# A change to a kernel

A Trainium2 kernel in Tile. Each change is traced through the code before it is run; then its result is given, and at the end why.

## The inputs

From the reference program:

~~~python
D_MODEL = 1024
BATCH = 1
SEQ = 2048
DEPTH = 1
GRID_W = 64
CTX_LEN = 256
HEAD_DIM = 64
EPS = 1e-6
A_WIDTH = D_MODEL // 4
A_HEADS = A_WIDTH // HEAD_DIM
A_CHUNK = 128
B_WIDTH = D_MODEL // 2
B_HEADS = B_WIDTH // HEAD_DIM
B_KV_HEADS = 2
B_GROUP = B_HEADS // B_KV_HEADS
B_KV_WIDTH = B_KV_HEADS * HEAD_DIM
Q_BLOCK = 128
ROPE_AXIS_DIM = HEAD_DIM // 2
ROPE_BASE = 10000.0
C_WIDTH = D_MODEL // 4
C_HEADS = C_WIDTH // HEAD_DIM
C_CHUNK = 64
MIX_WIDTH = A_WIDTH + B_WIDTH + C_WIDTH
OFF_B = 2 * A_WIDTH
OFF_KV = OFF_B + B_WIDTH
OFF_C = OFF_KV + 2 * B_KV_WIDTH
OFF_G = OFF_C + 4 * C_WIDTH
IN_WIDTH = OFF_G + C_WIDTH
N_GROUPS = 4
EXPERTS_PER_GROUP = 8
N_EXPERTS = N_GROUPS * EXPERTS_PER_GROUP
TOP_K = 2
D_FF_EXPERT = D_MODEL // 2
MOE_BLOCK = 128
kernel_name = 'hybrid_dit_gmlp_gqa_hgrn2_hmoe'
_drawn_inputs = setup_inputs
def setup_inputs(seed: int = 0) -> dict:
    key = jax.random.key(seed)
    ks = jax.random.split(key, 24)
    nrm = lambda k, shape, scale: jax.random.normal(k, shape, jnp.float32) * scale
    return {
        'x': nrm(ks[0], (BATCH, SEQ, D_MODEL), 1.0),
        'c': nrm(ks[1], (BATCH, D_MODEL), 1.0),
        'ctx': nrm(ks[2], (BATCH, CTX_LEN, D_MODEL), 1.0),
        'c_ctx': nrm(ks[3], (D_MODEL,), 1.0),
        'w_mod': nrm(ks[4], (DEPTH, D_MODEL, 6 * D_MODEL), 0.5 * D_MODEL ** -0.5),
        'b_mod': nrm(ks[5], (DEPTH, 6 * D_MODEL), 0.02),
        'norm1_w': 1.0 + nrm(ks[6], (DEPTH, D_MODEL), 0.02),
        'w_in': nrm(ks[7], (DEPTH, D_MODEL, IN_WIDTH), D_MODEL ** -0.5),
        'w_s': nrm(ks[8], (DEPTH, A_HEADS, A_CHUNK, A_CHUNK), A_CHUNK ** -0.5),
        'b_s': 1.0 + nrm(ks[9], (DEPTH, A_HEADS, A_CHUNK), 0.02),
        'q_norm_w': 1.0 + nrm(ks[10], (DEPTH, HEAD_DIM), 0.02),
        'k_norm_w': 1.0 + nrm(ks[11], (DEPTH, HEAD_DIM), 0.02),
        'hgrn_lb_logits': nrm(ks[12], (DEPTH, 2, C_WIDTH), 1.0),
        'hgrn_norm_w': 1.0 + nrm(ks[13], (DEPTH, HEAD_DIM), 0.02),
        'w_out': nrm(ks[14], (DEPTH, MIX_WIDTH, D_MODEL), MIX_WIDTH ** -0.5),
        'norm2_w': 1.0 + nrm(ks[15], (DEPTH, D_MODEL), 0.02),
        'w_grp': nrm(ks[16], (DEPTH, D_MODEL, N_GROUPS), D_MODEL ** -0.5),
        'b_grp': nrm(ks[17], (DEPTH, N_GROUPS), 0.01),
        'w_exp': nrm(ks[18], (DEPTH, D_MODEL, N_EXPERTS), D_MODEL ** -0.5),
        'b_exp': nrm(ks[19], (DEPTH, N_EXPERTS), 0.01),
        'w1': nrm(ks[20], (DEPTH, N_EXPERTS, D_MODEL, D_FF_EXPERT), D_MODEL ** -0.5),
        'w3': nrm(ks[21], (DEPTH, N_EXPERTS, D_MODEL, D_FF_EXPERT), D_MODEL ** -0.5),
        'w2': nrm(ks[22], (DEPTH, N_EXPERTS, D_FF_EXPERT, D_MODEL), D_FF_EXPERT ** -0.5),
    }
def setup_inputs(seed=0):
    import zlib
    import numpy as np
    out = dict(_drawn_inputs(seed))
    spreads = {}
    factors = {'ctx': 8.0,
     'c_ctx': 5.46,
     'norm1_w': 7.859,
     'b_s': 8.0,
     'q_norm_w': 8.0,
     'k_norm_w': 8.0,
     'hgrn_norm_w': 8.0,
     'norm2_w': 4.704,
     'b_grp': 25.05,
     'b_exp': 23.276}
    for name, (base, spread) in spreads.items():
        noise = np.random.default_rng([zlib.crc32(name.encode()), seed]).standard_normal(out[name].shape)
        drawn = base * np.exp(spread * noise) if base else spread * noise
        out[name] = __import__('jax').numpy.asarray(drawn.astype(out[name].dtype))
    for name, factor in factors.items():
        out[name] = (out[name] * factor).astype(out[name].dtype)
    return out
~~~

## The kernel

This version passes the check below. Parts that the changes do not touch are left out, as marked.

~~~python
import math
from contextlib import ExitStack
import numpy as np
import concourse.bass as bass
import concourse.tile as tile
from concourse import mybir
from concourse._compat import with_exitstack
F32 = mybir.dt.float32
F32R = mybir.dt.float32r
F16 = mybir.dt.float16
I32 = mybir.dt.int32
U8 = mybir.dt.uint8
AF = mybir.ActivationFunctionType
OP = mybir.AluOpType
# ... lines 15 to 17 left out
P = 128
D = 1024
KT = D // P
CTX = 256
SEQ = 2048
NT = (CTX + SEQ) // P
NC = CTX // P
EPS = 1e-6
ENGINES = {getattr(mybir.EngineType, e) for e in ("PE", "Activation", "DVE", "Pool")}
LV = 7
E_ = 32
UP = 4096.0
CAP = 2560
CAPS = [6] + [5] * 3 + [4] * 3 + [3] * 4 + [2] * 10 + [1] * 11
def weave(*gens):
    done = [0] * len(gens)
    live = set(range(len(gens)))
# ... lines 35 to 51 left out
        for _, fn in due:
# ... lines 53 to 56 left out
class Kern:
    def __init__(self, tc, a, scr):
        self.tc, self.nc, self.a, self.scr = tc, tc.nc, a, scr
    def split(self, hi, lo, src, hi_eng=None):
        nc = self.nc
        if hi_eng is None:
            nc.scalar.activation(hi, src, AF.Copy)
        else:
            hi_eng.tensor_copy(hi, src)
        nc.vector.tensor_tensor(lo, src, hi, op=OP.subtract)
    def mm3(self, out, l, r, start, stop):
        mm = self.nc.tensor.matmul
        mm(out, l[0], r[0], start=start, stop=False)
        mm(out, l[0], r[1], start=False, stop=False)
        mm(out, l[1], r[0], start=False, stop=stop)
    def mod(self):
        nc, tc, a, per = self.nc, self.tc, self.a, self.per
        self.mod_d = self.scr("mod_d", [2, 6 * D])
# ... lines 75 to 89 left out
    def mod_gen(self, wp, tag, bufs, r):
# ... lines 91 to 103 left out
        for k in range(KT):
            if k == 0 and not r:
                ps = self.ps.tile([P, 512], F32, name="mod_ps", tag=self.mod_tag[0], bufs=self.mod_tag[1])
            for hf in range(2):
# ... lines 108 to 110 left out
                ws = [w] if hf == 0 else ws + [w]
# ... lines 112 to 136 left out
        nc.gpsimd.tensor_tensor(out, out, self.mhalf.to_broadcast(list(out.shape)), op=OP.pow)
# ... lines 138 to 140 left out
        ps = self.ps.tile([P, 512], F32, name="ps_r", tag="pt", bufs=2)
# ... lines 142 to 181 left out
    def load_w(self, c0, cols, k0, ks, hi, lo, st, tag, bufs):
        nc = self.nc
        src = self.a["w_in"].rearrange("(k p) c -> p k c", p=P)
        w = st.tile([P, ks, cols], F32, name="wst", tag=tag, bufs=bufs)
        nc.sync.dma_start(w, src[:, k0:k0 + ks, c0:c0 + cols])
        def split(n=2 if ks * cols > 1024 else 1):
            for i in range(n):
                s, d = (slice(o + i * ks // n, o + (i + 1) * ks // n) for o in (0, k0))
                self.split(hi[:, d], lo[:, d], w[:, s])
                yield
        return split()
    def hgrn1(self):
# ... lines 194 to 199 left out
        with ExitStack() as es:
            cst = es.enter_context(tc.tile_pool(name="s1ac", bufs=1, reuse_waits="tile"))
# ... lines 202 to 224 left out
            seq = list(range(1, n)) + [0]
# ... lines 226 to 299 left out
    def stage_w(self, pool, hp):
        self.wA = {}
        self.wst = []
        src = self.a["w_in"].rearrange("(k p) c -> p k c", p=P)
# ... lines 304 to 337 left out
    def hgrn_proj(self, c, pool, H, X):
        nc, ps = self.nc, self.ps
# ... lines 340 to 349 left out
        F = pool.tile([P, 4, 256], F32, name="F")
# ... lines 351 to 358 left out
        def gates(g, pz):
# ... lines 360 to 363 left out
            def scale():
# ... lines 365 to 398 left out
        def values(i, pv):
            def act():
                nc.scalar.activation(V[:, i], pv[:, :256], AF.Copy)
                if not ctx:
                    sg = pool.tile([P, 256], F32, name="sgg", tag="t1k")
                    nc.scalar.activation(sg, pv[:, 256:], AF.Sigmoid)
                    def gate():
# ... lines 406 to 421 left out
    def hgrn_levels(self, c, pool, X):
        nc, ps = self.nc, self.ps
        msk = self.hcst[3]
        ctx = c == 0
        F, K, V = X["F"], X["K"], X["V"]
        Q, As = X.get("Q"), X.get("A")
        lo, up = slice(0, 64), slice(64, 128)
        T = [F.rearrange("p h t -> p (h t)")]
        pair = lambda y, b: y.rearrange("p h (n s b) -> p (h n) s b", s=2, b=b)
        def keys(l):
            b = 1 << l
            k, t = pair(K, b), T[l].rearrange("p (n s) -> p n s", s=2)
            nb = t.shape[1]
# ... lines 435 to 453 left out
        def queries(l):
            b = 1 << l
            q, t = pair(Q, b), T[l].rearrange("p (n s) -> p n s", s=2)
            nb = t.shape[1]
# ... lines 458 to 510 left out
    def hgrn2(self, pool):
        nc, ps, a = self.nc, self.ps, self.a
# ... lines 513 to 520 left out
        for _ in range(self.UL):
# ... lines 522 to 536 left out
        def front(n):
            rows = slice(n * P, (n + 1) * P)
# ... lines 539 to 564 left out
        def gate(n):
# ... lines 566 to 575 left out
    def second(self):
# ... lines 577 to 582 left out
        with ExitStack() as es:
            cst = es.enter_context(tc.tile_pool(name="s1bc", bufs=1, reuse_waits="tile"))
# ... lines 585 to 589 left out
            order = list(range(NT))
            what = {i: "k" if i < NC else "qk" if i in late else "qak" for i in order}
            F, H, S, Q, KX, M = {}, {}, {}, {}, {}, {}
            def load(i):
                hf = fp.tile([P, KT, P], F32, name="hf", bufs=2)
                nc.sync.dma_start(hf, self.h_d[i])
                cs = endp.tile([P, 2, 64], F32, name="csn", bufs=2)
# ... lines 597 to 601 left out
            ws = cst.tile([P, 4, P], F32, name="ws")
# ... lines 603 to 614 left out
            def parts(i):
                hf, cs = F.pop(i)
# ... lines 617 to 622 left out
            def stage_a(i, p, tb):
                r = pool.tile([P, 14], F32, name="r14", bufs=3)
                st = S[i] = dict(r=r, tb=tb)
                if "q" in p:
                    sq = st["sq"] = pool.tile([P, 8, 64], F32, name="sq", bufs=2)
                    st["q"] = p["q"].rearrange("p (h d) -> p h d", d=64)
                    nc.scalar.activation(sq, st["q"], AF.Square)
                    nc.vector.tensor_reduce(r[:, :8], sq, axis=AX.X, op=OP.add)
                if "a" in p:
                    gl = st["gl"] = endp.tile([P, 8, 64], F32, name="gl", bufs=2)
                    nc.scalar.activation(gl, p["a"].rearrange("p (h d) -> p h d", d=64), AF.Gelu_apprx_tanh)
                if "k" in p:
                    sk = st["sk"] = pool.tile([P, 2, 64], F32, name="sk", bufs=2)
                    pk = p["k"]
                    st["k"] = pk[:, :128].rearrange("p (h d) -> p h d", d=64)
                    nc.scalar.activation(sk, st["k"], AF.Square)
                    nc.vector.tensor_reduce(r[:, 8:10], sk, axis=AX.X, op=OP.add)
                if "a" in p:
                    sv = endp.tile([P, 4, 64], F32, name="sv", bufs=1)
                    nc.scalar.activation(sv, gl[:, 4:8], AF.Square)
                    nc.vector.tensor_reduce(r[:, 10:14], sv, axis=AX.X, op=OP.add)
                s = slice(0 if "q" in p else 8 if "k" in p else 10, 14 if "a" in p else 10)
                self.powm(r[:, s], r[:, s], 64)
                if "k" in p:
                    vv = self.VV[:, i].rearrange("p (g s) d -> p s g d", s=2)
                    v = pk[:, 128:].rearrange("p (g d) -> p g d", d=64)
                    nc.scalar.activation(vv[:, 0], v, AF.Copy)
                    nc.vector.tensor_tensor(vv[:, 1], v, vv[:, 0], op=OP.subtract)
                    nc.gpsimd.tensor_scalar(self.V16[:, i], vv[:, 0], -65504.0, 65504.0, op0=OP.max, op1=OP.min)
# ... lines 652 to 659 left out
            def stage_b(i):
                st = S.pop(i)
                tb, r = st["tb"], st["r"]
                bc = lambda a, b: r[:, a:b, None].to_broadcast([P, b - a, 64])
                if "k" in st:
                    k = KX[i] = pool.tile([P, 2, 64], F32, name="kt", bufs=2)
                    nc.vector.tensor_tensor(k, st["k"], bc(8, 10), op=OP.mult)
                    if i < NC:
                        nc.gpsimd.tensor_tensor(k, k, wn[:, 1, None].to_broadcast([P, 2, 64]), op=OP.mult)
                if "q" in st:
                    q = Q[i] = midp.tile([P, 8, 64], F32, name="qtm", bufs=2)
                    nc.vector.tensor_tensor(q, st["q"], bc(0, 8), op=OP.mult)
                if "gl" in st:
                    gl = M[i] = st["gl"]
                    nc.gpsimd.tensor_tensor(gl[:, 4:8], gl[:, 4:8], bc(10, 14), op=OP.mult)
                if "q" in st:
                    rope(q, q, st["sq"], tb, 0, 8)
                    rope(k, k, st["sk"], tb, 1, 2)
            def put_q(i):
                q, n = Q.pop(i), i - NC
                pt = ps.tile([P, 4, P], F32, name="pqt", tag="pt", bufs=2)
# ... lines 681 to 685 left out
            def put_k(i):
                kx = KX.pop(i)
                pt = ps.tile([64, 2, P], F32, name="pkt", tag="pt", bufs=2)
# ... lines 689 to 739 left out
            def first():
# ... lines 741 to 747 left out
    QB = 512
    SHIFT = 8.0 * math.log(16.0)
    def load_q(self, b, h, pool, tag, bufs):
        qf = pool.tile([P, self.QB], F32, name="qf", tag=tag, bufs=bufs)
        src = self.qT_d[h // 2, (h % 2) * 64:(h % 2) * 64 + 64, b * self.QB:(b + 1) * self.QB]
# ... lines 753 to 755 left out
    def prep(self, h, qf, pool, qp, n, pt):
# ... lines 757 to 764 left out
        kk = self.k2[:, g].rearrange("p n t -> p (n t)")
# ... lines 766 to 774 left out
        nc.vector.tensor_reduce(nm, mx, axis=AX.X, op=OP.max, negate=True)
# ... lines 776 to 790 left out
    LA, NB, NF, PL, SL = 5, 8, 6, 8, 2
    def attention(self):
# ... lines 793 to 795 left out
        with ExitStack() as es:
            pool = es.enter_context(tc.tile_pool(name="att", bufs=2, reuse_waits="tile"))
            ps = es.enter_context(tc.tile_pool(name="attps", bufs=2, space=PSUM, reuse_waits="tile"))
            cst = es.enter_context(tc.tile_pool(name="attc", bufs=1, reuse_waits="tile"))
# ... lines 800 to 814 left out
            def scores(b, h, j, q, p):
# ... lines 816 to 820 left out
                pf = pool.tile([P, QB], F32, name="pf", bufs=self.NF)
# ... lines 822 to 872 left out
            for n, (b, h) in enumerate(todo):
                p, more = [], n + 2 < len(todo)
                for j in range(NT):
# ... lines 876 to 880 left out
                    if j == NT - 2 and more:
                        nxt = start(n + 2, qf)
# ... lines 883 to 896 left out
    def put_yT(self, y, k0, n, pool):
        nc = self.nc
        pt = self.ps.tile([P, 2, P], F32, name="pyt", tag="pa", bufs=2)
# ... lines 900 to 922 left out
    def out_router(self):
# ... lines 924 to 926 left out
        with ExitStack() as es:
            cst = es.enter_context(tc.tile_pool(name="s3c", bufs=1, reuse_waits="tile"))
# ... lines 929 to 931 left out
            cs = dict(g1=g1)
            w = self.wO
            N = SEQ // P
            Y, X, L, R = {}, {}, {}, {}
            Y[0] = self.Y0
            for n in range(N + 2):
# ... lines 938 to 954 left out
                if n - 1 in X:
                    R[n - 1] = self.logits(n - 1, pool, ps, X.pop(n - 1), cs)
                if n < N:
                    X[n] = self.out_post(n, pool, po, cs)
            self.ranks(pool, ps, cs["ones"], cs["Mc"])
    def out_consts(self, cst, pool, cs):
# ... lines 961 to 964 left out
        n2 = cst.tile([P, D], F32, name="n2")
        nc.sync.dma_start(n2, a["n2"].to_broadcast([P, D]))
# ... lines 967 to 970 left out
        nc.sync.dma_start(br, a["b_r"].to_broadcast([P, 36]))
# ... lines 972 to 977 left out
        eoff = cst.tile([P, E_], F32, name="eoff")
        nc.vector.tensor_scalar(eoff, self.iota, float(CAP), None, op0=OP.mult)
        Mc = cst.tile([P, E_], F32, name="Mc")
        nc.gpsimd.memset(Mc, 0.0)
        dat = cst.tile([P, SEQ // P, 2, 2], I32, name="dat")
        for k in range(2):
            nc.gpsimd.iota(dat[:, :, k, 0], pattern=[[P, SEQ // P]], base=0, channel_multiplier=1)
        z = pool.tile([P, D], F32, name="xtok", tag="xtok")
# ... lines 986 to 988 left out
        cs.update(A2=A2, B2=B2, wr=wr, br=br, tri=tri, ones=ones, im=im, eoff=eoff, Mc=Mc, dat=dat)
    def out_load(self, n, rd, yt, yh, yl):
# ... lines 991 to 993 left out
        for i in range(2):
            nc.sync.dma_start(rd[64 * i:64 * i + 64], self.rden_d[b].rearrange("(k i) t -> i k t", i=2)[i:i + 1, :, c:c + P]
                              .to_broadcast([64, 4, P]))
        nc.gpsimd.tensor_tensor(yt[:, 2:6], yt[:, 2:6], rd, op=OP.mult)
        self.split(yh, yl, yt)
        return yh, yl
    def out_post(self, n, pool, po, cs):
        nc, a = self.nc, self.a
        rows = slice(n * P, (n + 1) * P)
        x = pool.tile([P, D], F32, name="xtok", tag="xtok")
        nc.sync.dma_start(x, a["x_tok"][CTX + n * P:CTX + (n + 1) * P, :])
        xn = pool.tile([P, D], F32, name="xn")
        nc.vector.tensor_tensor(xn, po.rearrange("p a b -> p (a b)"), cs["g1"], op=OP.mult)
        nc.gpsimd.tensor_tensor(xn, xn, x, op=OP.add)
        nc.sync.dma_start(a["out"][rows], xn)
        r = pool.tile([P, 1], F32, name="r2")
        nc.scalar.activation(x, xn, AF.Square, accum_out=r)
        self.powm(r, r, D)
        h2 = pool.tile([P, D], F32, name="h2")
        nc.vector.scalar_tensor_tensor(h2, xn, r, cs["A2"], op0=OP.mult, op1=OP.mult)
        nc.gpsimd.tensor_tensor(h2, h2, cs["B2"], op=OP.add)
        nc.sync.dma_start(self.h2_d[rows], h2)
        return h2
    def logits(self, n, pool, ps, h2, cs):
        nc = self.nc
        ht = pool.tile([P, KT, P], F32, name="h2T", bufs=1)
        for hf in range(2):
            pt = ps.tile([P, 4, P], F32, name="pht")
            for k in range(4):
                c = 4 * hf + k
                nc.tensor.transpose(pt[:, k], h2[:, c * P:(c + 1) * P], self.ident)
            nc.scalar.activation(ht[:, 4 * hf:4 * hf + 4], pt, AF.Copy)
        pl = ps.tile([P, 128], F32, name="plg")
        lg = pl[:, :36]
        for k in range(KT):
            nc.tensor.matmul(lg, ht[:, k], cs["wr"][:, k], start=(k == 0), stop=(k == KT - 1))
        return self.route(n, pool, lg, cs) + (pl,)
    def first_max(self, pool, v, m, n, im, name):
# ... lines 1032 to 1035 left out
        nc.vector.tensor_reduce(i, e, axis=AX.X, op=OP.min)
        nc.vector.tensor_scalar(e, im[:, :n], i, None, op0=OP.is_equal)
        return e
    def route(self, n, pool, lgp, cs):
        nc = self.nc
        V = nc.vector
        T = lambda s, nm: pool.tile([P] + s, F32, name=nm)
        lg = T([36], "lg")
        V.tensor_tensor(lg, lgp, cs["br"], op=OP.add)
        im = cs["im"]
        gm, ngm = T([1], "gm"), T([1], "ngm")
        V.tensor_reduce(gm, lg[:, :4], axis=AX.X, op=OP.max)
# ... lines 1048 to 1053 left out
        V.tensor_tensor(em, lg[:, 4:].rearrange("p (g e) -> p g e", g=4),
                        og[:, :, None].to_broadcast([P, 4, 8]), op=OP.mult)
        ei = T([8], "ei")
        V.tensor_reduce(ei, em.rearrange("p g e -> p e g"), axis=AX.X, op=OP.add)
        v1, v2 = T([1], "v1"), T([1], "v2")
        V.tensor_reduce(v1, ei, axis=AX.X, op=OP.max)
        o1 = self.first_max(pool, ei, v1, 8, im, "o1")
        V.scalar_tensor_tensor(ei, o1, -3.0e38, ei, op0=OP.mult, op1=OP.add)
        V.tensor_reduce(v2, ei, axis=AX.X, op=OP.max)
# ... lines 1063 to 1068 left out
        dat = cs["dat"]
# ... lines 1070 to 1073 left out
        for k, o in enumerate((o1, o2)):
            V.tensor_tensor(M[:, k], og[:, :, None].to_broadcast([P, 4, 8]),
                            o[:, None, :].to_broadcast([P, 4, 8]), op=OP.mult)
        Mv = M.rearrange("p k g e -> p k (g e)")
        Ms = T([E_], "Ms")
        V.tensor_tensor(Ms, Mv[:, 0], Mv[:, 1], op=OP.add)
        return Mv, Ms
    def route_slots(self, n, pool, ps, cs, Mv, Ms, pl):
        nc = self.nc
        V = nc.vector
        T = lambda s, nm: pool.tile([P] + s, F32, name=nm)
        dat = cs["dat"]
        pre = pl[:, 64:64 + E_]
        nc.tensor.matmul(pre, cs["tri"], Ms, start=True, stop=False)
        nc.tensor.matmul(pre, cs["ones"], cs["Mc"], start=False, stop=True)
        V.tensor_tensor(cs["Mc"], cs["Mc"], Ms, op=OP.add)
        S = T([E_], "S")
        V.tensor_tensor(S, pre, cs["eoff"], op=OP.add)
        sl = T([2], "sl")
        j = T([E_], "junk")
        for k in range(2):
            V.scalar_tensor_tensor(j, S, 1.0, Mv[:, k], op0=OP.mult, op1=OP.mult, accum_out=sl[:, k:k + 1])
        si = pool.tile([P, 2], I32, name="si")
        V.tensor_copy(si, sl)
        for k in range(2):
            nc.gpsimd.indirect_dma_start(
                out=self.tab_d, out_offset=bass.IndirectOffsetOnAxis(ap=si[:, k:k + 1], axis=0),
                in_=dat[:, n, k], in_offset=None)
    def table_init(self, pool):
        nc = self.nc
        self.tab_d = self.scr("tab_d", [E_ * CAP, 2], I32)
        t = pool.tile([P, P, 2], I32, name="tinit", tag="t1k")
        nc.gpsimd.memset(t, 0)
        nc.gpsimd.iota(t[:, :, 0], pattern=[[1, P]], base=SEQ, channel_multiplier=0)
        n = E_ * CAP // P // P
# ... lines 1109 to 1111 left out
    def ranks(self, pool, ps, ones, Mc):
# ... lines 1113 to 1115 left out
        nc.tensor.matmul(c[:, :E_], ones, Mc, start=True, stop=True)
        nc.tensor.matmul(c[:E_, 64:65], Mc, ones[:, 0:1], start=True, stop=True)
        T = lambda s, nm: pool.tile([E_] + s, F32, name=nm, bufs=1)
        cr, cc = T([E_], "cr"), T([1], "cc")
        V.tensor_copy(cr, c[:E_, :E_])
        V.tensor_copy(cc, c[:E_, 64:65])
        lt = T([E_], "lt32")
        nc.sync.dma_start(lt, self.a["lt"])
        g, e, rk = T([E_], "g32"), T([E_], "e32"), T([1], "rk")
# ... lines 1125 to 1127 left out
        V.tensor_reduce(rk, g, axis=AX.X, op=OP.add)
        V.tensor_scalar(e, self.iota[:E_], rk, None, op0=OP.is_equal)
        ic = T([1], "ic")
        nc.gpsimd.iota(ic, pattern=[[0, 1]], base=0, channel_multiplier=1, allow_small_or_imprecise_dtypes=True)
        pp = ps.tile([P, 128], F32, name="pperm", tag="plg")
        nc.tensor.matmul(pp[0:1, :E_], ic, e, start=True, stop=True)
        V.tensor_copy(self.perm, pp[0:1, :E_])
        cp, ov, tp = T([1], "cp"), T([1], "ov"), T([1], "tp")
        bi = pool.tile([E_, 1], I32, name="bi", bufs=1)
        V.tensor_scalar(cp, rk, -1.0, None, op0=OP.is_gt)
        for m in range(2, max(CAPS) + 1):
            V.tensor_scalar(tp, rk, float(sum(c >= m for c in CAPS)), None, op0=OP.is_lt)
            V.tensor_tensor(cp, cp, tp, op=OP.add)
        V.tensor_scalar(cp, cp, 64.0, None, op0=OP.mult)
        V.tensor_tensor(ov, cc, cp, op=OP.subtract)
        V.tensor_scalar(ov, ov, 0.0, 127.0, op0=OP.max, op1=OP.add)
        V.tensor_copy(bi, ov)
        V.tensor_scalar(bi, bi, 7, None, op0=OP.arith_shift_right)
        V.tensor_copy(ov, bi)
        V.tensor_scalar(tp, ic, float(CAP), None, op0=OP.mult)
        V.tensor_tensor(cp, cp, tp, op=OP.add)
        le = T([E_], "le32")
        nc.sync.dma_start(le, self.a["le"])
        inc = ps.tile([P, 128], F32, name="pinc", tag="plg")
        nc.tensor.matmul(inc[:E_, 0:1], le, ov, start=True, stop=True)
        ie, st = T([1], "ie"), T([1], "st")
        V.tensor_copy(ie, inc[:E_, 0:1])
        V.tensor_tensor(st, ie, ov, op=OP.subtract)
        io = T([64], "io64")
        nc.gpsimd.iota(io, pattern=[[1, 64]], base=0, channel_multiplier=0, allow_small_or_imprecise_dtypes=True)
        a1, a2 = T([64], "a1"), T([64], "a2")
        V.tensor_scalar(a1, io, st, None, op0=OP.is_ge)
        V.tensor_scalar(a2, io, ie, None, op0=OP.is_lt)
        V.tensor_tensor(a1, a1, a2, op=OP.mult)
        ro = T([64], "ro64")
        V.tensor_scalar(ro, io, st, float(P), op0=OP.subtract, op1=OP.mult)
        V.tensor_scalar(ro, ro, cp, None, op0=OP.add)
        V.tensor_tensor(ro, ro, a1, op=OP.mult)
        fb = ps.tile([P, 2, 64], F32, name="pfb", tag="plg")
        nc.tensor.matmul(fb[0:1, 0], ic, a1, start=True, stop=True)
        nc.tensor.matmul(fb[0:1, 1], ones[:E_, 0:1], ro, start=True, stop=True)
        V.tensor_copy(self.fbl[:, 0], fb[0:1, 0])
        V.tensor_copy(self.fbl[:, 1], fb[0:1, 1])
# ... lines 1171 to 1308 stand in the diff
                    nc.vector.tensor_tensor(sg[z], p1[z], sg[z], op=OP.add)
                    nc.vector.tensor_tensor(ac[z], p3[z], ac[z], op=OP.add)
                    nc.scalar.activation(sg[z], sg[z], AF.Silu, scale=1.0 / UP)
                    nc.vector.scalar_tensor_tensor(ac[z], ac[z], 1.0 / UP, sg[z], op0=OP.mult, op1=OP.mult)
# ... lines 1313 to 1344 stand in the diff
                nc.vector.scalar_tensor_tensor(y[:n], src[:n], idx[r][:n, j, 1:2].bitcast(F32), g2[:n],
                                               op0=OP.mult, op1=OP.mult)
# ... lines 1347 to 1362 stand in the diff
        n = nc.values_load(self.fbn[0:1, 0:1], min_val=0, max_val=64)
        with tc.For_i(0, n, 1) as i:
            with tc.tile_pool(name="ov", bufs=1) as pool, tc.tile_pool(name="ovp", bufs=1, space=PSUM) as ps:
                g2 = pool.tile([P, D], F32, name="g2o")
                nc.sync.dma_start(g2, self.mod_d[0:1, 5 * D:6 * D].to_broadcast([P, D]))
                e = nc.sync.value_load(self.fbl[0:1, 0, bass.ds(i, 1)], min_val=0, max_val=E_ - 1)
                row = nc.sync.value_load(self.fbl[0:1, 1, bass.ds(i, 1)], min_val=0, max_val=E_ * CAP - P)
                t = pool.tile([P, 2], I32, name="idxo")
                nc.sync.dma_start(t, self.tab_d[bass.ds(row, P)])
                xg = pool.tile([P, D], F32, name="xgo")
                nc.gpsimd.indirect_dma_start(out=xg, out_offset=None, in_=self.h2_d,
                                             in_offset=bass.IndirectOffsetOnAxis(ap=t[:, 0:1], axis=0))
                xt = pool.tile([P, KT, P], F32, name="xto")
                pt = ps.tile([P, KT, P], F32, name="pto")
                for k in range(KT):
                    nc.tensor.transpose(pt[:, k], xg[:, k * P:(k + 1) * P], self.ident)
                for s in range(2):
                    nc.vector.tensor_copy(xt[:, 4 * s:4 * s + 4], pt[:, 4 * s:4 * s + 4])
                hs = []
                for nm in ("w1", "w3"):
                    p = ps.tile([P, 512], F32, name="po" + nm)
                    for k in range(KT):
                        w = pool.tile([P, 512], F32, name="wo", bufs=3)
                        nc.sync.dma_start(w, a[nm][bass.ds(e, 1), k * P:(k + 1) * P, :].rearrange("o p f -> p (o f)"))
                        nc.tensor.matmul(p, xt[:, k], w, start=(k == 0), stop=(k == KT - 1))
                    hs.append(p)
                sg = pool.tile([P, 512], F32, name="sgo")
                nc.scalar.activation(sg, hs[0], AF.Silu)
                nc.vector.tensor_tensor(sg, hs[1], sg, op=OP.mult)
                pa = ps.tile([P, 4, P], F32, name="pao")
                for k in range(4):
                    nc.tensor.transpose(pa[:, k], sg[:, k * P:(k + 1) * P], self.ident)
                at = pool.tile([P, 4, P], F32, name="ato")
                nc.vector.tensor_copy(at, pa)
                py = ps.tile([P, 2, 512], F32, name="pyo")
                for k in range(4):
                    w = pool.tile([P, D], F32, name="w2o", bufs=2)
                    nc.sync.dma_start(w, a["w2"][bass.ds(e, 1), k * P:(k + 1) * P, :].rearrange("o p f -> p (o f)"))
                    for s in range(2):
                        nc.tensor.matmul(py[:, s], at[:, k], w[:, s * 512:(s + 1) * 512],
                                         start=(k == 0), stop=(k == 3))
                y = pool.tile([P, D], F32, name="yo")
                nc.vector.scalar_tensor_tensor(y, py.rearrange("p a b -> p (a b)"), t[:, 1:2].bitcast(F32), g2,
                                               op0=OP.mult, op1=OP.mult)
                nc.gpsimd.indirect_dma_start(out=a["out"], out_offset=bass.IndirectOffsetOnAxis(ap=t[:, 0:1], axis=0),
                                             in_=y, in_offset=None, compute_op=OP.add)
    def run(self):
        nc, tc, a = self.nc, self.tc, self.a
        with ExitStack() as es:
            self.per = es.enter_context(tc.tile_pool(name="per", bufs=1))
            per = self.per
            self.ident = per.tile([P, P], F32, name="ident")
            nc.sync.dma_start(self.ident, a["ident"])
            self.mhalf = per.tile([P, 1], F32, name="mhalf")
            nc.gpsimd.memset(self.mhalf, -0.5)
            self.ss = per.tile([P, NT], F32, name="ss")
            self.rs = per.tile([P, NT], F32, name="rs")
            self.sc = per.tile([P, 2 * KT + 30], F32, name="sc")
            self.perm = per.tile([1, E_], I32, name="perm")
            self.fbl = per.tile([1, 2, 64], I32, name="fbl")
            self.fbn = per.tile([1, 1], I32, name="fbn")
            self.yT_d = self.scr("yT_d", [SEQ // P, P, KT, P])
            self.Ta = per.tile([P, NT, 4], F32, name="Ta")
            self.iota = per.tile([P, E_], F32, name="iota")
            nc.gpsimd.iota(self.iota, pattern=[[1, E_]], base=0, channel_multiplier=0,
                           allow_small_or_imprecise_dtypes=True)
            with tc.manual_schedule(engines=ENGINES):
# ... lines 1430 to 1437 left out
            with kps:
                wos = ExitStack()
                wp = wos.enter_context(tc.tile_pool(name="wO", bufs=1, side="right", reuse_waits="tile"))
                self.wO = [wp.tile([P, KT, D], F32R, name="wO" + x) for x in "hl"]
                self.wst_pool = wos.enter_context(tc.tile_pool(name="attw", bufs=1, side="right", reuse_waits="tile"))
                with tc.manual_schedule(engines=ENGINES):
# ... lines 1444 to 1447 left out
def host(inputs):
# ... lines 1449 to 1452 left out
    zf, zb = w[:, 1536:1792].reshape(D, 4, 64), w[:, 1792:2048].reshape(D, 4, 64)
    wz = np.stack([zf, zb], 2).reshape(D, 512)
# ... lines 1455 to 1468 left out
    return {
# ... lines 1470 to 1476 left out
        "w1": f("w1")[0], "w3": f("w3")[0], "w2": f("w2")[0],
        "hmask": masks, "ident": np.eye(P, dtype=np.float32),
# ... lines 1479 to 1482 left out
def hybrid_block(tc, args, names):
    a = dict(zip(names, args))
    with tc.tile_pool(name="scratch", bufs=1, space=DRAM) as dp:
        Kern(tc, a, lambda n, s, d=F32: dp.tile(s, d, name=n)).run()
def kernel(**inputs):
# ... lines 1488 to 1491 left out
    for name, arr in host(inputs).items():
        arr = np.ascontiguousarray(arr)
        arrays[f"in_{name}_dram"] = arr
        names.append(name)
        args.append(nc.dram_tensor(f"in_{name}_dram", arr.shape, mybir.dt.from_np(arr.dtype),
                                   kind="ExternalInput").ap())
    names.append("out")
    args.append(nc.dram_tensor("out_0_dram", (SEQ + P, D), F32, kind="ExternalOutput").ap())
# ... lines 1500 to 1502 left out
    return r.results[0]["out_0_dram"][:SEQ].reshape(1, SEQ, D)
~~~

## The check

Each version is built for the chip and then run in the instruction-level simulator with its race detector on. The run must end, and the outputs must be finite and agree with the reference within bounds. A version can fail by a data race, a semaphore race, a deadlock, NaN or inf, wrong values, a read of memory that it has not written, or a refusal by the build. The simulator fills memory that was never written with NaN and refuses most reads of bytes that still belong to an earlier tile. Tile gives a tile its slot at its first write; tiles of one tag take their slots in the order in which the code first writes them, while other ready work may be reordered; a deadlock over slots is found when the kernel is built.

## Change 1, to the kernel above

~~~diff
--- before.py
+++ after.py
@@ -1171,138 +1171,153 @@
         tt = ps.tile([P, 128], F32, name="ptt", tag="plg")
         nc.tensor.matmul(tt[0:1, 0:1], ov, ones[:E_, 0:1], start=True, stop=True)
         V.tensor_copy(self.fbn, tt[0:1, 0:1])
-    W13, W2R, STG, PW = 15, 7, 6, 0
+    W13, W2R, STG = 15, 7, 5
+    PACE = 7.5
     def moe(self):
         nc, tc, a = self.nc, self.tc, self.a
         big = [r for r in range(E_) if CAPS[r] > 2]
         few = [r for r in range(E_) if CAPS[r] == 1]
         order = [r for p in zip(big, few) for r in p] + [r for r in range(E_) if CAPS[r] == 2]
         tabv = self.tab_d.rearrange("(e r) c -> e r c", e=E_)
+        nb = lambda r: (CAPS[r] + 1) // 2
+        seq = [(r, j) for r in order for j in range(nb(r))]
+        half = lambda r, j: 2 * j + 1 == CAPS[r]
         with ExitStack() as es:
             pool = es.enter_context(tc.tile_pool(name="moe", bufs=2, reuse_waits="tile"))
             ps = es.enter_context(tc.tile_pool(name="moep", bufs=1, space=PSUM, reuse_waits="tile"))
             g2 = pool.tile([P, D], F32, name="g2", bufs=1)
             nc.sync.dma_start(g2, self.mod_d[0:1, 5 * D:6 * D].to_broadcast([P, D]))
             nc.vector.tensor_scalar(g2, g2, 1.0 / UP, None, op0=OP.mult)
-            ev, idx = {}, {}
+            idx, XG, XT, AC, AT, W = {}, {}, {}, {}, {}, {}
             def fetch_idx(r):
                 e = nc.gpsimd.value_load(self.perm[0:1, r:r + 1], min_val=0, max_val=E_ - 1)
                 n = CAPS[r] // 2
-                t = pool.tile([P, 4, 2], I32, name="idx", bufs=4)
+                t = pool.tile([P, 4, 2], I32, name="idx", bufs=7)
                 if n:
                     nc.gpsimd.dma_start(t[:, :n],
                                         tabv[bass.ds(e, 1), :n * P].rearrange("o (j p) c -> p (o j) c", p=P))
+                idx[r] = t
                 if CAPS[r] % 2:
                     nc.gpsimd.dma_start(t[:64, n:n + 1], tabv[bass.ds(e, 1), n * P:n * P + 64]
                                         .rearrange("o (j p) c -> p (o j) c", p=64))
-                idx[r] = t
-            def rows(r, j):
-                return 64 if 2 * j + 1 == CAPS[r] else P
             def pieces():
-                for r in order:
-                    ev[r] = nc.sync.value_load(self.perm[0:1, r:r + 1], min_val=0, max_val=E_ - 1)
-                    for kk in range(4):
-                        for m, src in enumerate((a["w1"], a["w3"])):
-                            yield r, ("w1", "w3")[m], kk, src[bass.ds(ev[r], 1), kk * 256:(kk + 1) * 256, :] \
-                                .rearrange("o (k p) f -> p (o k) f", p=P)
-                    for k in range(4):
-                        yield r, "w2", k, a["w2"][bass.ds(ev[r], 1), k * P:(k + 1) * P, :] \
-                            .rearrange("o p f -> p (o f)")
-            dq, W = [], {}
+                use = []
+                for i, (r, j) in enumerate(seq + [(None, 0)]):
+                    if j == 0 and r is not None:
+                        use += [(r, w, kk) for kk in range(4) for w in ("w1", "w3")]
+                    if i and seq[i - 1][1] == 0:
+                        use += [(seq[i - 1][0], "w2", k) for k in range(4)]
+                ev = {}
+                for r, w, k in use:
+                    if r not in ev:
+                        ev[r] = nc.sync.value_load(self.perm[0:1, r:r + 1], min_val=0, max_val=E_ - 1)
+                    src = a[w][bass.ds(ev[r], 1)]
+                    if w == "w2":
+                        yield (r, w, k), src[:, k * P:(k + 1) * P, :].rearrange("o p f -> p (o f)")
+                    else:
+                        yield (r, w, k), src[:, k * 256:(k + 1) * 256, :].rearrange("o (k p) f -> p (o k) f", p=P)
+            dq = []
             gen = pieces()
+            free = dict(w13=self.W13, w2=self.W2R)
+            kind = lambda w: "w2" if w == "w2" else "w13"
             def pump():
                 p = next(gen, None)
                 if p is None:
                     return
-                r, w, k, src = p
                 st = pool.tile([P, 1024], F32, name="wstage", bufs=self.STG)
-                d = st if w == "w2" else st.rearrange("p (k f) -> p k f", k=2)
-                nc.sync.dma_start(d, src)
-                dq.append((r, w, k, st))
+                nc.sync.dma_start(st if p[0][1] == "w2" else st.rearrange("p (k f) -> p k f", k=2), p[1])
+                dq.append((p[0], st))
             def split_next():
-                if not dq:
-                    return
-                r, w, k, st = dq.pop(0)
-                tag, n = ("w2", self.W2R) if w == "w2" else ("w13", self.W13)
+                key, st = dq.pop(0)
+                tag = kind(key[1])
+                n = self.W2R if tag == "w2" else self.W13
+                free[tag] -= 1
                 h = pool.tile([P, 1024], F32R, name=tag + "h", bufs=n)
                 l = pool.tile([P, 1024], F16, name=tag + "l", bufs=n)
                 nc.scalar.activation(h, st, AF.Copy, scale=UP)
-                e = nc.gpsimd if self.PW and len(W) % self.PW == 0 else nc.vector
-                e.scalar_tensor_tensor(l, st, UP, h, op0=OP.mult, op1=OP.subtract)
-                W[r, w, k] = (h, l)
+                nc.vector.scalar_tensor_tensor(l, st, UP, h, op0=OP.mult, op1=OP.subtract)
+                W[key] = (h, l)
                 pump()
-            def split_upto(r, w, k):
+            def need(r, w, k):
                 while (r, w, k) not in W:
                     split_next()
-            XT, AT = {}, {}
-            def stage_a(r, j):
-                if j == 0:
-                    fetch_idx(r)
-                n = rows(r, j)
-                xg = pool.tile([P, D], F32, name="xg", bufs=1)
+                    clock[0] = max(clock[0] - self.PACE, -self.PACE)
+                return W[r, w, k]
+            clock = [0.0]
+            def ahead(t):
+                clock[0] = min(clock[0] + t, 3 * self.PACE)
+                while clock[0] >= self.PACE and dq and free[kind(dq[0][0][1])] > 0:
+                    split_next()
+                    clock[0] -= self.PACE
+            def half16(o, x):
+                nc.gpsimd.tensor_scalar(o, x, -65504.0, 65504.0, op0=OP.max, op1=OP.min)
+            def gather(i):
+                r, j = seq[i]
+                n = 64 if half(r, j) else P
+                xg = XG[i] = pool.tile([P, D], F32, name="xg", bufs=2)
                 nc.gpsimd.indirect_dma_start(
                     out=xg[:n], out_offset=None, in_=self.h2_d,
                     in_offset=bass.IndirectOffsetOnAxis(ap=idx[r][:n, j, 0:1], axis=0))
+            def rows(i):
+                n = 64 if half(*seq[i]) else P
+                xg = XG.pop(i)
                 pt = ps.tile([P, KT, n], F32, name="pxt")
                 for k in range(KT):
                     nc.tensor.transpose(pt[:, k], xg[:n, k * P:(k + 1) * P], self.ident[:n, :n])
                 h = pool.tile([P, KT, P], F32R, name="xh", bufs=2)
+                l = h[:, :, 64:] if n == 64 else pool.tile([P, KT, P], F32R, name="xl", bufs=2)
                 b = pool.tile([P, KT, P], F16, name="xb", bufs=2)
-                if n == 64:
-                    self.split(h[:, :, :64], h[:, :, 64:], pt)
-                    half16(b[:, :, :64], h[:, :, :64])
-                    XT[r, j] = (h, None, b)
-                    return
-                l = pool.tile([P, KT, P], F32R, name="xl", bufs=2)
                 for s in range(2):
                     ss = slice(4 * s, 4 * s + 4)
-                    self.split(h[:, ss], l[:, ss], pt[:, ss])
-                    half16(b[:, ss], h[:, ss])
-                XT[r, j] = (h, l, b)
-            def half16(o, x):
-                nc.gpsimd.tensor_scalar(o, x, -65504.0, 65504.0, op0=OP.max, op1=OP.min)
-            def mm2(x, ps2, ws, cs, last):
-                mm = nc.tensor.matmul
+                    self.split(h[:, ss, :n], l[:, ss], pt[:, ss])
+                    half16(b[:, ss, :n], h[:, ss, :n])
+                XT[i] = h, l, b
+            def hidden(i):
+                n = 64 if half(*seq[i]) else P
+                ac = AC.pop(i)
+                pt = ps.tile([P, 4, n], F32, name="pat")
+                for k in range(4):
+                    nc.tensor.transpose(pt[:, k], ac[:n, k * P:(k + 1) * P], self.ident[:n, :n])
+                h = pool.tile([P, 4, P], F32R, name="ah", bufs=1)
+                l = h[:, :, 64:] if n == 64 else pool.tile([P, 4, P], F32R, name="al", bufs=1)
+                b = pool.tile([P, 4, P], F16, name="ab", bufs=1)
+                self.split(h[:, :, :n], l, pt)
+                half16(b[:, :, :n], h[:, :, :n])
+                AT[i] = h, l, b
+            def mm(i, out, x, ws, cs, last):
+                small = half(*seq[i])
                 h, l, b = x
-                def low():
-                    for n, c in enumerate(cs):
-                        for i in range(2):
-                            z = slice(64 * i, 64 * i + 64)
-                            mm(ps2[i][z], b[:, c, :64], ws[i][n][1], start=False, stop=False,
-                               tile_position=(0, 64 * i))
-                if l is None and cs[0]:
-                    low()
-                for n, c in enumerate(cs):
-                    for i in range(2):
-                        wh = ws[i][n][0]
-                        mm(ps2[i], h[:, c], wh, start=(c == 0), stop=(l is None and c == last))
-                        if l is not None:
-                            mm(ps2[i], l[:, c], wh, start=False, stop=False)
-                if l is not None:
-                    for n, c in enumerate(cs):
-                        for i in range(2):
-                            mm(ps2[i], b[:, c], ws[i][n][1], start=False, stop=(c == last))
-                if l is None and not cs[0]:
-                    low()
-            seq = [(r, j) for r in order for j in range((CAPS[r] + 1) // 2)]
-            nxt = {order[i]: order[i + 1] for i in range(len(order) - 1)}
-            def stage_b(r, j):
-                x = XT.pop((r, j))
+                first = small and (cs[0] // 2) % 2 == 1
+                for low in ((True, False) if first else (False, True)):
+                    for m, c in enumerate(cs):
+                        for s in range(2):
+                            w = ws[s][m][low]
+                            if not low:
+                                nc.tensor.matmul(out[s], h[:, c], w, start=(c == 0), stop=(first and c == last))
+                                if not small:
+                                    nc.tensor.matmul(out[s], l[:, c], w, start=False, stop=False)
+                            elif small:
+                                z = slice(64 * s, 64 * s + 64)
+                                nc.tensor.matmul(out[s][z], b[:, c, :64], w, start=False, stop=False,
+                                                 tile_position=(0, 64 * s))
+                            else:
+                                nc.tensor.matmul(out[s], b[:, c], w, start=False, stop=(c == last))
+            def gate_up(i):
+                r, j = seq[i]
+                x = XT.pop(i)
                 p1 = ps.tile([P, 512], F32, name="ph1")
                 p3 = ps.tile([P, 512], F32, name="ph3")
-                last = j == (CAPS[r] + 1) // 2 - 1
                 for kk in range(4):
-                    for w in ("w1", "w3"):
-                        split_upto(r, w, kk)
-                    ws = [[[v[:, k * 512:(k + 1) * 512] for v in W[r, w, kk]] for k in range(2)] for w in ("w1", "w3")]
-                    mm2(x, (p1, p3), ws, (2 * kk, 2 * kk + 1), KT - 1)
-                    if last and r in nxt:
-                        for _ in range(2):
-                            if dq and dq[0][0] == nxt[r] and dq[0][1] != "w2":
-                                split_next()
+                    pcs = [need(r, w, kk) for w in ("w1", "w3")]
+                    ws = [[[v[:, k * 512:(k + 1) * 512] for v in pc] for k in range(2)] for pc in pcs]
+                    mm(i, (p1, p3), x, ws, (2 * kk, 2 * kk + 1), KT - 1)
+                    if j == nb(r) - 1:
+                        free["w13"] += 2
+                    ahead(6.5 if half(r, j) else 12)
+                    yield
                 sg = pool.tile([P, 512], F32, name="sg", bufs=1)
-                ac = pool.tile([P, 512], F32, name="ac", bufs=1)
-                if x[1] is None:
+                ac = AC[i] = pool.tile([P, 512], F32, name="ac", bufs=1)
+                if half(r, j):
                     z = slice(0, 64)
                     nc.scalar.activation(sg[z], p1[64:], AF.Copy)
                     nc.scalar.activation(ac[z], p3[64:], AF.Copy)
@@ -1313,32 +1328,24 @@
                 else:
                     nc.scalar.activation(sg, p1, AF.Silu, scale=1.0 / UP)
                     nc.vector.scalar_tensor_tensor(ac, p3, 1.0 / UP, sg, op0=OP.mult, op1=OP.mult)
-                AT[r, j] = ac
-            def stage_c(r, j):
-                ac = AT.pop((r, j))
-                n = rows(r, j)
-                pt = ps.tile([P, 4, n], F32, name="pat")
-                for k in range(4):
-                    nc.tensor.transpose(pt[:, k], ac[:n, k * P:(k + 1) * P], self.ident[:n, :n])
-                h = pool.tile([P, 4, P], F32R, name="ah", bufs=1)
-                l = None
-                b = pool.tile([P, 4, P], F16, name="ab", bufs=1)
-                if n == 64:
-                    self.split(h[:, :, :64], h[:, :, 64:], pt)
-                    half16(b[:, :, :64], h[:, :, :64])
-                else:
-                    l = pool.tile([P, 4, P], F32R, name="al", bufs=1)
-                    self.split(h, l, pt)
-                    half16(b, h)
+                yield
+            def down(i):
+                r, j = seq[i]
+                x = AT.pop(i)
                 py = ps.tile([P, 2, 512], F32, name="py")
+                out = py[:, 0], py[:, 1]
                 for k in (0, 2):
-                    split_upto(r, "w2", k + 1)
-                    ws = [[[v[:, s * 512:(s + 1) * 512] for v in W[r, "w2", k + i]] for i in range(2)] for s in range(2)]
-                    mm2((h, l, b), (py[:, 0], py[:, 1]), ws, (k, k + 1), 3)
+                    pcs = [need(r, "w2", k + m) for m in range(2)]
+                    ws = [[[v[:, s * 512:(s + 1) * 512] for v in pc] for pc in pcs] for s in range(2)]
+                    mm(i, out, x, ws, (k, k + 1), 3)
+                    if j == nb(r) - 1:
+                        free["w2"] += 2
+                    ahead(6.5 if half(r, j) else 12)
                 y = pool.tile([P, D], F32, name="ysb", bufs=1)
-                pf = py.rearrange("p a b -> p (a b)")
-                src = pf
-                if l is None:
+                src = pf = py.rearrange("p a b -> p (a b)")
+                n = P
+                if half(r, j):
+                    n = 64
                     nc.scalar.activation(y[:64], pf[64:], AF.Copy)
                     nc.vector.tensor_tensor(y[:64], pf[:64], y[:64], op=OP.add)
                     src = y
@@ -1347,16 +1354,35 @@
                 nc.gpsimd.indirect_dma_start(
                     out=a["out"], out_offset=bass.IndirectOffsetOnAxis(ap=idx[r][:n, j, 0:1], axis=0),
                     in_=y[:n], in_offset=None, compute_op=OP.add)
-            for _ in range(self.STG):
-                pump()
-            stage_a(*seq[0])
-            for i, b in enumerate(seq):
-                if i + 1 < len(seq):
-                    stage_a(*seq[i + 1])
-                stage_b(*b)
-                if i:
-                    stage_c(*seq[i - 1])
-            stage_c(*seq[-1])
+            def fetch(i):
+                if i < len(seq) and seq[i][1] == 0:
+                    fetch_idx(seq[i][0])
+            N = len(seq)
+            with tc.manual_schedule(engines=ENGINES):
+                for i in range(4):
+                    fetch(i)
+                for _ in range(self.STG):
+                    pump()
+                gather(0)
+                gather(1)
+                rows(0)
+                for i in range(N):
+                    fetch(i + 4)
+                    if i + 2 < N:
+                        gather(i + 2)
+                    g = gate_up(i)
+                    next(g)
+                    if i:
+                        hidden(i - 1)
+                    next(g)
+                    if i + 1 < N:
+                        rows(i + 1)
+                    for _ in g:
+                        pass
+                    if i:
+                        down(i - 1)
+                hidden(N - 1)
+                down(N - 1)
         self.overflow()
     def overflow(self):
         nc, tc, a = self.nc, self.tc, self.a
~~~

### Trace

1. Hunks in order.
- Constants: `STG` goes 6 to 5, `PW` is dropped, `PACE = 7.5` is new.
- Setup: `nb`, `seq`, `half`; dicts by block index; `idx` bufs 4 to 7; `idx[r] = t` moves above the odd DMA.
- `pieces` emits weights in order of use; `free` counts ring slots; `split_next` loses its empty guard and the Pool option.
- `need`, `ahead` and `clock` pace the splits.
- `gather` is parted from `rows`; `xg` bufs 1 to 2; the 64-row case now splits `pxt` in two halves.
- `mm` replaces `mm2`, with another order of low and high products.
- `gate_up` is a generator; `hidden` and `down` replace `stage_c`.
- The driver runs under `tc.manual_schedule(engines=ENGINES)`.

2. Space. `wstage` loses 4 KiB, `xg` gains 4 KiB, and `idx` gains three tiles of 32 bytes. In KiB: wstage 20, w13 60+30, w2 28+14, xg 8, xh 8, xl 8, xb 4, ah/al/ab 5, sg/ac 4, ysb 4, g2 4, for 197. The `per` pool adds about 2. The Trainium skill's SBUF page leaves about 208, so roughly 9 KiB remain. PSUM: pxt 2 banks, ph1 1, ph3 1, pat 1, py 2, so 7 of 8.

3. Can the piece order disagree with the order of `need`? `use` puts the gates of `seq[i]` first, then w2 of `seq[i-1]` if its j is 0. The driver emits `gate_up(i)`, then `down(i-1)`. First trips: r=0 has CAPS 6, so blocks 0, 1, 2; r=21 is block 3; r=1 is blocks 4, 5, 6. Pieces: gates(0), w2(0) at i=1, gates(21) at 3, gates(1) then w2(21) at 4, w2(1) at 5. Needs: `gate_up(0)`, `down(0)` after `gate_up(1)`, `gate_up(3)`, `gate_up(4)`, `down(3)`, `down(4)`. The sequences match. The last expert has CAPS 2, j=0, and the `(None, 0)` entry emits its w2. `dq.pop(0)` never meets an empty list, since `need` only asks for keys still ahead and each split pumps one more.

4. Can a split wait for a slot whose last reader comes later in program order? `ahead` tests `free[...] > 0`, but `need` does not. At a gate need with j=0, the preceding expert's last `gate_up` has returned four times 2 slots, so live w13 pieces are this expert's own, at most 7 before a split, against 15. At a w2 need, the former expert's last `down` is finished, so at most 3 of 7 are live. Could `need` for a gate run through a blocked w2 head? w2(`seq[i-1]`) is listed before gates(`seq[i+1]`), and `down(i-1)` precedes `gate_up(i+1)`, so it is already split. Middle trip, block 1 of r=0: 8 live, `ahead` may take gates(21) up to 7, then free is 0 and the loop stops; block 2, last for r=0, frees 2 after each kk. Release follows allocation order, so piece n finds piece n-15 released. `free` rises only after `mm` is emitted. No cycle here.

5. Staging: 5 pumps, then each pump follows the split that reads the tile five back. The DMA waits on a split already emitted.

6. Single-buffer tiles under fixed order. Iteration i: `gather(i+2)`, kk 0, `hidden(i-1)`, kk 1, `rows(i+1)`, kk 2, kk 3, activation, `down(i-1)`.
- `ac(i)` is written after `hidden(i-1)` read `ac(i-1)`.
- `ph1`/`ph3` of i start after the activation of i-1.
- `ah`, `al`, `ab` of i-1 are written after `down(i-2)` read theirs.
- `xh(i+1)` takes the slot of i-1, whose `gate_up` is finished.
- `xg(i+2)` takes the slot of i, read in `rows(i)` one iteration earlier; at i=0, `rows(0)` precedes `gather(2)`.
- `py` and `ysb` follow the former `down`.
Each wait points backwards. At the end i=N-1 skips `rows`, then `hidden(N-1)` and `down(N-1)` run with AC and AT set.

7. `idx` lifetime: at `fetch(i+4)` the live blocks are i-1 to i+3, five experts at most, and the new one makes six of 7. The slot being reused belongs to an expert whose scatter was emitted earlier. `fetch(i+4)` also comes well before `gather(i+4)`. An odd-cap expert fills `t[:64, n:n+1]`, exactly what the gather reads with n=64 and j=CAPS//2. With CAPS 1 only column 0 is written, and only it is read.

8. PSUM in `rows` with n=64. `pt` is 8·64·4 = 2048 bytes, one bank, where the old code did one split. Now the ScalarE read of `pt[:, 4:8]` could meet the VectorE read of `pt[:, 0:4]`. The Trainium skill's PSUM page calls even read against read in one bank and quadrant a collision. Both accesses are to one tile, however, and Tile's bank tracker serializes any same-bank pair from two engines within a tensor, manual order or not as far as printed. At n=128 each half fills its own bank. This costs time, not correctness.

9. Accumulation in `mm`. Small block, gate: cs[0]=0 runs high first with start at c=0 over all 128 partitions, then low. cs[0]=2 gives low, high; 4 high, low; 6 low, high with stop at c=7. For `down`: 0 high, low; 2 low, high with stop at c=3. Each low product adds to `out[s][z]` after the start set the bits for the whole tile. The full block starts with h at c=0, then l, and stops on low at c==last. Transposes in between go to pxt or pat, other banks, so their clearing does not touch these groups.

10. Indexing. Gate `ws[s][m]` is (w1 or w3, k half); down `ws[s][m]` is (column half, piece). `low` as a bool selects h or l. `l = h[:, :, 64:]` for small blocks has shape [P,8,64], and `l[:, ss]` fits `pt[:, ss]`. `h[:, c]` then carries high rows 0-63 and low rows 64-127, both written. low·w1 goes to p1[0:64] and low·w3 to p3[64:128]; the tail adds the halves, so either position counts once. `b[:, c, :64]` is written by `half16`. In `down`, n is P or 64 before the multiply and scatter.

11. Operands: `half16` on Pool reads SBUF only. `a[w][bass.ds(ev[r], 1)]` is then sliced again and rearranged; extents are 1, 128 or 256 rows, and 512 or 1024 columns, inside the tensors. Two sync registers may be live instead of one. Slicing a dynamic pattern twice and `value_load` under manual scheduling rest on the builder. Whether the call of `moe` is already inside a manual schedule is in left-out lines.

12. DRAM: scatters to `a["out"]` remain tracked read-modify-writes of the same tensor, and padding rows are as before. Gathers only read `h2_d`.

13. Weighing: no certain fault. The riskiest new access is the unguarded ring write in `need`, closed by the match between `use` and the driver with `free[...] += 2`; next is the one-bank halved read of `pxt`, closed by same-bank serialization. A residual chance lies in the builder's handling of the new manual block. The forecast is a pass.

Verdict before the run: it passes the check (chance of passing: 80 in 100).

### Result

The version passed the check. It also gave the right result on a Trainium2 chip.

## Why change 1 passed

A near version deadlocked:

~~~text
DeadlockException: Deadlock detected!
Tile idx_26219 (needed by I-26220, InstDMACopy from kernel.py::1205) is waiting for a slot of tag 'idx' (without tag= or offset=, a tile's tag is its name) of pool 'moe' (bufs=5); all of that tag's slots are held by idx_25162, idx_25509, idx_25675, idx_25853, idx_26056.
Tile wstage_26409 (needed by I-26410, InstDMACopy from kernel.py::1240) is waiting for a slot of tag 'wstage' (without tag= or offset=, a tile's tag is its name) of pool 'moe' (bufs=5); all of that tag's slots are held by wstage_26304, wstage_26310, wstage_26328, wstage_26334, wstage_26381.
[cut]
~~~

From that version to this one (the hunks that bear on the fault; 6 others are left out):

~~~diff
--- before.py
+++ after.py
@@ -1189,17 +1188,10 @@
             g2 = pool.tile([P, D], F32, name="g2", bufs=1)
             nc.sync.dma_start(g2, self.mod_d[0:1, 5 * D:6 * D].to_broadcast([P, D]))
-            g2s = pool.tile([P, 512], F32, name="g2s", bufs=1)
-            up = pool.tile([P, 1], F32, name="up", bufs=1)
-            for i in range(2):
-                nc.sync.dma_start(g2s[64 * i:64 * i + 64],
-                                  self.mod_d[0:1, 5 * D + 512 * i:5 * D + 512 * i + 512].to_broadcast([64, 512]))
-                nc.gpsimd.memset(up[64 * i:64 * i + 64], float(i))
-            for t in (g2, g2s):
-                nc.vector.tensor_scalar(t, t, 1.0 / UP, None, op0=OP.mult)
+            nc.vector.tensor_scalar(g2, g2, 1.0 / UP, None, op0=OP.mult)
             idx, XG, XT, AC, AT, W = {}, {}, {}, {}, {}, {}
             def fetch_idx(r):
                 e = nc.gpsimd.value_load(self.perm[0:1, r:r + 1], min_val=0, max_val=E_ - 1)
                 n = CAPS[r] // 2
-                t = pool.tile([P, 4, 2], I32, name="idx", bufs=5)
+                t = pool.tile([P, 4, 2], I32, name="idx", bufs=7)
                 if n:
                     nc.gpsimd.dma_start(t[:, :n],
~~~

The place most easily broken is the `idx` ring under `tc.manual_schedule(engines=ENGINES)`. In trip i, `fetch(i + 4)` stands before `down(i - 1)`, whose multiply and scatter are the last readers of that block's `idx`. Blocks i-1 to i+4 may therefore each need a tile.

Among the early experts, six consecutive blocks span at most five experts. At the tail they span six: second block of r=10, then r=31, 11, 12, 13, 14. The fetch for r=14 comes while five tiles are held, and the oldest is released only by `down` of r=10's second block, later in the fixed order. `bufs=7` leaves one slot spare.

The near version has `name="idx", bufs=5`, and the message shows exactly five holders and an `idx` DMA waiting. That the waiting tile is r=14's is likely; the message gives no expert. The `wstage` wait is likely downstream: the message gives that tag 5 slots, and the passing version has `STG` at 5 too. The other difference printed, `g2s` and `up`, does not touch the order of `fetch`, `gather` and `down`; the six hunks left out are said not to bear on the fault.

The deciding rule comes from the code's fixed order and the message: a tile cannot wait for a slot whose last reader comes after it in that order on the same engine. The near version yielded no program for a chip.

The trace in hindsight. Step 7 decided it: "five experts at most, and the new one makes six of 7" recounts correctly, and six exceeds the near version's five slots.

Step 13 named the ring write in `need` as the riskiest access, whereas the near run failed at `idx`; the piece-order argument of steps 3 and 4 still holds.

The pass settles the doubt of step 11 on double slicing and `value_load` under manual scheduling, which leaned on the builder. Step 8's halved `pxt` reads relied on Tile's same-bank serialization; the build, simulator and chip run gave no contradiction. Whether an outer schedule encloses `moe` remains in left-out lines.

To carry over. When a fixed schedule moves a prefetch ahead of the last reader of older tiles of the same tag, count distinct live tiles at that point, including the new one, over the stretch where every block starts a new expert, and compare with `bufs`.
